# Hybrid transformer: two gated-attention blocks, then two layers mixing attention, convolution, recurrence

A Trainium2 kernel in Tile, and a series of changes to it. Each change is traced through the code, then its result is given.

The kernel streams weights from DRAM in chunks of two 1024-column halves; `high` and `low` split each half into an `F32R` part and a remainder on the scalar and vector engines, and `mm3` adds three matmul products into a PSUM accumulator. `Prog.run` walks the chunk list, queues each chunk's evacuation in `pending`, and emits it after the first half of the next chunk's matmuls, or before them if that chunk has a `need`. Generators such as `first_stats`, `ln_task` and `mix_lo` carry the remaining work and are advanced between matmuls; `need`, `after` and `drain` make a chunk or an evacuation wait until a named generator has left the task list. The residual stream `X` stays in SBUF as two tiles of eight slices each, with 16 meta columns in front of 256 tokens. Block 1 runs 16 attention groups and a second attention, then `layer(0)` and `layer(1)` run, and a final `resid` loop normalises `X` and stores it.

## The inputs

The reference program's inputs, by name, type and shape:

~~~text
x: float32 [1, 256, 2048]
a_norm: float32 [1, 2048]
a_w_in: float32 [1, 2048, 16384]
a_rel_bias: float32 [1, 32, 513]
a_w_out: float32 [1, 4096, 2048]
kv_norm: float32 [2048]
kv_w: float32 [2048, 8192]
f_w: float32 [2048, 32]
f_b: float32 [32]
b_norm: float32 [1, 2048]
b_w_in: float32 [1, 2048, 8192]
b_w_out: float32 [1, 4096, 2048]
final_norm: float32 [2048]
meta_tokens_2: float32 [16, 2048]
ln_in_g_2: float32 [2048]
ln_in_b_2: float32 [2048]
w_in_2: float32 [2, 2048, 5120]
conv_dw_w_2: float32 [2, 31, 512]
conv_dw_b_2: float32 [2, 512]
conv_ln_g_2: float32 [2, 512]
conv_ln_b_2: float32 [2, 512]
conv_pw_w_2: float32 [2, 512, 512]
conv_pw_b_2: float32 [2, 512]
attn_sinks_2: float32 [2, 16]
lru_conv_w_2: float32 [2, 4, 512]
lru_conv_b_2: float32 [2, 512]
lru_wa_2: float32 [2, 8, 64, 64]
lru_ba_2: float32 [2, 512]
lru_wx_2: float32 [2, 8, 64, 64]
lru_bx_2: float32 [2, 512]
lru_lambda_2: float32 [2, 512]
w_out_2: float32 [2, 2048, 2048]
ln_post_g_2: float32 [2, 2048]
ln_post_b_2: float32 [2, 2048]
~~~

## The kernel

This version passes the check below. Parts that the changes do not touch are left out, as marked.

~~~python
import math
from contextlib import ExitStack
import numpy as np
import concourse.bass as bass
import concourse.tile as tile
from concourse import mybir
from concourse._compat import with_exitstack
F32 = mybir.dt.float32
F32R = mybir.dt.float32r
AF = mybir.ActivationFunctionType
ALU = mybir.AluOpType
AX = mybir.AxisListType
PSUM = bass.MemoryType.PSUM
DRAM = bass.MemoryType.DRAM
P = 128
S = 256
NM = 16
L = S + NM
LW = L + 2
HS = 8 * LW
NFIRST = 16
NI = 3
TAB = 2 * L + 128 + 416 + 16
FILL = 2500.0
MID = 4
SQB = 3
BACK = 4000.0
KT = 16
DM = 2048
DI = 4096
NH = 32
SC_A = 128.0 ** -0.5
SC_2 = 64.0 ** -0.5
NEG = -1.0e30
LOOK = 3
RAWB = 5
ALPHA = 4.0 ** 0.25
N_CONV = 31
BACC = {"dynamic_dma_scratch_size": 1024}
_W = [("a_norm", 16), ("kv_norm", 16), ("b_norm", 16), ("final", 16), ("lng", 16), ("lnb", 16)]
# ... lines 41 to 44 left out
COL = {}
# ... lines 46 to 49 left out
NP_ = _n
class Estimate:
    SETS = {"Exp": "e", "Ln": "e", "Silu": "s", "Sigmoid": "g", "Sqrt": "q", "Tanh": "e"}
    def __init__(self):
        self.clk = {"pe": 0.0, "dve": 0.0, "act": 0.0, "dma": 0.0, "pool": 0.0}
        self.use, self.base, self.ring, self.act_set, self.done = {}, {}, {}, None, 0.0
# ... lines 56 to 65 left out
    def alloc(self, tag, bufs, t):
        r = self.ring.setdefault(tag, [])
        if len(r) >= bufs:
            self.base[t.tensor.name] = r[-bufs]
        r.append(t.tensor.name)
# ... lines 71 to 122 left out
    def __init__(self, est, eng, obj):
        self.est, self.eng, self.obj = est, eng, obj
# ... lines 125 to 136 left out
class Pool:
    def __init__(self, est, pool, bufs=1):
        self.est, self.pool, self.bufs = est, pool, bufs
    def tile(self, shape, dtype, tag=None, name=None, **k):
        t = self.pool.tile(shape, dtype, **({"tag": tag} if tag else {}), name=name, **k)
        self.est.alloc((id(self), tag or name), k.get("bufs", self.bufs), t)
        return t
class Chunk:
    def __init__(self, mm, begin=None, evac=None, spawn=(), need=(), after=()):
        self.mm, self.begin, self.evac = mm, begin, evac
        self.spawn, self.need, self.after = spawn, need, after
class Prog:
    def __init__(self, nc, est, lanes, wstream, raw, hl):
        self.nc, self.est, self.ws, self.raw, self.hl = nc, est, wstream, raw, hl
        self.V, self.SA = lanes
        self.chunks, self.tasks, self.pending = [], [], []
        self.rawt, self.ht, self.loaded = {}, {}, 0
        self.ready, self.said, self.forced, self.later = {}, {}, False, []
    def add(self, c):
        self.chunks.append(c)
    def load(self, i):
        ci, h = divmod(i, 2)
        if ci >= len(self.chunks):
            return
        t = self.raw.tile([P, 1024], F32, tag="raw", name=f"raw{i}")
        self.nc.sync.dma_start(out=t, in_=self.ws[ci][:, 1024 * h:1024 * h + 1024])
        self.rawt[i] = t
    def ahead(self, i):
        while self.loaded <= i:
            self.load(self.loaded)
            self.loaded += 1
    def high(self, i):
        if i < 2 * len(self.chunks):
            self.ahead(i)
            self.ht[i] = [self.hl.tile([P, 1024], F32R, tag="wh", name=f"wh{i}", bufs=LOOK + 2)]
            self.SA.copy(out=self.ht[i][0], in_=self.rawt[i])
    def low(self, i):
        if i < 2 * len(self.chunks):
            Lo = self.hl.tile([P, 1024], F32R, tag="wl", name=f"wl{i}", bufs=LOOK + 1)
            self.V.tensor_tensor(out=Lo, in0=self.rawt.pop(i), in1=self.ht[i][0].bitcast(F32), op=ALU.subtract)
            self.ht[i].append(Lo)
            self.ahead(i + RAWB)
    def defer(self, f):
        self.later.append(f)
    def spawn(self, g):
        self.tasks.append(g)
        self.ready[g] = self.est.done
        return g
    def advance(self, g):
# ... lines 186 to 193 left out
        return said
    def step(self, force=False):
        clk = self.est.clk
        late = []
        for g in list(self.tasks):
            if self.said.get(g) == "fill":
                late.append(g)
                continue
            if force or (self.ready.get(g, 0.0) <= clk["pe"] and max(clk["dve"], clk["act"]) < clk["pe"] + BACK):
                self.advance(g)
        for g in late:
# ... lines 205 to 207 left out
    def force(self):
        self.forced = True
        self.step(True)
        self.forced = False
    def drain(self, names):
        n, named = 0, lambda: [g for g in self.tasks if g.gi_code.co_name in names]
        while named():
            e0 = dict(self.est.clk)
            for g in named():
                while g in self.tasks and self.advance(g) == "fill":
                    pass
            if e0 == self.est.clk:
                self.force()
            n += 1
            assert n < 2000, names
    def run(self):
        for i in range(LOOK + 1):
            self.prepare(i)
            self.high(i)
            if i < LOOK:
                self.low(i)
        for i in range(2 * len(self.chunks)):
            ci, h = divmod(i, 2)
            c = self.chunks[ci]
            self.high(i + LOOK + 1)
            self.low(i + LOOK)
            if h == 0:
                if c.need:
                    self.flush()
                    self.drain(c.need)
                if c.begin:
                    c.begin()
            H, Lo = self.ht.pop(i)
            c.mm(h, H, Lo)
            self.flush()
            self.step()
            if h == 1:
                if c.evac:
                    self.pending.append(lambda c=c: (self.drain(c.after), c.evac()))
                for g in c.spawn:
                    self.pending.append(lambda g=g: self.spawn(g()))
        self.flush()
        self.forced = True
        while self.tasks:
            self.step(True)
    def flush(self):
        todo, self.pending, self.later = self.pending + self.later, [], []
        self.est.done = 0.0
        for e in todo:
            e()
@with_exitstack
def hybrid_kernel(ctx: ExitStack, tc: tile.TileContext, A: dict, stop=None, dump=None):
    nc = tc.nc
    ctx.enter_context(tc.manual_schedule())
    const = ctx.enter_context(tc.tile_pool(name="const", bufs=1))
    slot = ctx.enter_context(tc.tile_pool(name="slot", bufs=1))
    rawp = ctx.enter_context(tc.tile_pool(name="rawp", bufs=RAWB))
    hlp = ctx.enter_context(tc.tile_pool(name="hlp", bufs=LOOK + 1))
    com = ctx.enter_context(tc.tile_pool(name="com", bufs=1))
    scope = ctx.enter_context(ExitStack())
    wk = scope.enter_context(tc.tile_pool(name="wk", bufs=1))
    pacc = ctx.enter_context(tc.tile_pool(name="pacc", bufs=3, space=PSUM))
    ps2 = scope.enter_context(tc.tile_pool(name="ps2", bufs=2, space=PSUM))
    ps1 = scope.enter_context(tc.tile_pool(name="ps1", bufs=1, space=PSUM))
    dram = ctx.enter_context(tc.tile_pool(name="dram", bufs=1, space=DRAM))
    est = Estimate()
    V, SA, TE, GP = (Lane(est, e, o) for e, o in (("dve", nc.vector), ("act", nc.scalar), ("pe", nc.tensor), ("pool", nc.gpsimd)))
    const, slot, com, wk, ps1 = (Pool(est, p) for p in (const, slot, com, wk, ps1))
    hlp, pacc, ps2 = Pool(est, hlp, LOOK + 1), Pool(est, pacc, 3), Pool(est, ps2, 2)
    prog = Prog(nc, est, (V, SA), A["wstream"], rawp, hlp)
    pv = const.tile([P, NP_], F32, name="pv")
    def new(tag, name, dt=F32R):
        return [slot.tile([P, 8, LW], dt, tag=tag + c, name=name + c) for c in "ab"]
    def tk(b, kt, c0=0, c1=S):
        return b[kt // 8][:, kt % 8, c0:c1]
    X = new("s0", "X", F32)
    nc.sync.dma_start(out=pv, in_=A["pvec"])
    def x_load(k0):
        nc.sync.dma_start(out=X[k0 // 8][:, k0 % 8:k0 % 8 + 4, NM:L], in_=A["xT"][:, k0:k0 + 4])
    x_load(0)
    ones = const.tile([P, P], F32, name="ones")
    V.memset(ones, 1.0)
    ident = const.tile([P, P], F32, name="ident")
    eps = const.tile([P, 2], F32, name="eps")
    V.memset(eps[:, 0:1], 1e-6)
    V.memset(eps[:, 1:2], 1e-5)
    SA.activation(out=ident[:, 0:1], in_=ones[:, 0:1], func=AF.Copy)
    fb = const.tile([32, 1], F32, name="fb")
    def late_consts():
        nc.sync.dma_start(out=ident, in_=A["ident"])
        nc.sync.dma_start(out=fb, in_=A["f_b"])
    def par(name, i, n=1):
        c = COL[name][0] + i
        return pv[:, c:c + n]
    st = {}
    def mm3(acc, H, Lo, j, mH, mL, first, last):
        w = slice(128 * j, 128 * j + 128)
        TE.matmul(acc, H[:, w], mH, start=first, stop=False)
        TE.matmul(acc, H[:, w], mL, start=False, stop=False)
        TE.matmul(acc, Lo[:, w], mH, start=False, stop=last)
    def fchunk(src, evac, n=S, c0=0, kt0=0, first=True, last=True, key="acc", tiles=16, **kw):
        def begin():
            if first:
                st[key] = pacc.tile([P, 512], F32, tag="acc", name="acc")
        def mm(h, H, Lo):
            a = st[key][:, :n]
            for j in range(8):
                kt = kt0 + 8 * h + j
                mH, mL = src(kt)
                mm3(a, H, Lo, j, mH, mL, first and h == 0 and j == 0, last and h == 1 and j == 7)
                if j < 7 and j % MID == MID - 1:
                    prog.step()
        def ev():
            evac(st_acc.pop())
        st_acc = []
        def mm_(h, H, Lo):
            mm(h, H, Lo)
            if h == 1 and last:
                st_acc.append(st[key])
        prog.add(Chunk(mm_, begin, ev if last else None, **kw))
    def pair(tH, tL, c0, n):
        return lambda kt: (tk(tH, kt, c0, c0 + n), tk(tL, kt, c0, c0 + n))
    def vchunk(half, tH, tL, evac, **kw):
        def begin():
            if half == 0:
                st["v0"] = pacc.tile([P, 512], F32, tag="acc", name="accv0")
                st["v1"] = pacc.tile([P, 512], F32, tag="acc", name="accv1")
        def mm(h, H, Lo):
            for j in range(4):
                kt = 8 * half + 4 * h + j
                w = slice(256 * j, 256 * j + 256)
                f, l = kt == 0, kt == 15
                for t in range(2):
                    a = st[f"v{t}"][:, :256]
                    sH = tk(tH, kt, 128 * t, 128 * t + 128)
                    sL = tk(tL, kt, 128 * t, 128 * t + 128)
                    TE.matmul(a, sH, H[:, w], start=f, stop=False)
                    TE.matmul(a, sH, Lo[:, w], start=False, stop=False)
                    TE.matmul(a, sL, H[:, w], start=False, stop=l)
        prog.add(Chunk(mm, begin, (lambda: evac(st["v0"], st["v1"])) if half == 1 else None, **kw))
    ssum = com.tile([P, L], F32, tag="ssum", name="ssum")
    def sq_acc(x, first, c0=NM, to=None):
        to = ssum if to is None else to
        if first:
            SA.activation(out=to[:, c0:], in_=x, func=AF.Square)
            return
        t = com.tile([P, L], F32, tag="sq", name="sq", bufs=SQB)
        SA.activation(out=t[:, c0:], in_=x, func=AF.Square)
        V.tensor_tensor(out=to[:, c0:], in0=to[:, c0:], in1=t[:, c0:], op=ALU.add)
    def sq_acc2(x, first, c0, to):
        if first:
            SA.activation(out=to[:, c0:], in_=x, func=AF.Square)
            return lambda: None
        t = com.tile([P, L], F32, tag="sq", name="sq", bufs=SQB)
        SA.activation(out=t[:, c0:], in_=x, func=AF.Square)
        return lambda: V.tensor_tensor(out=to[:, c0:], in0=to[:, c0:], in1=t[:, c0:], op=ALU.add)
    rs_b = wk.tile([P, S], F32, tag="rs_b", name="rs_b")
    rs_c = wk.tile([P, 2], F32, tag="rs_c", name="rs_c")
    def rms_stats():
        ps = ps2.tile([P, 512], F32, tag="s", name="ps_st")
        TE.matmul(ps[:, :S], ones, ssum[:, NM:], start=True, stop=True)
        for t in range(2):
            TE.matmul(ps[:, S + t:S + t + 1], ssum[:, NM + 128 * t:NM + 128 * t + 128], ones[:, 0:1], start=True, stop=True)
        yield
        SA.activation(out=rs_b, in_=ps[:, :S], func=AF.Sqrt, scale=1.0 / DM, bias=eps[:, 0:1])
        SA.activation(out=rs_c, in_=ps[:, S:S + 2], func=AF.Sqrt, scale=1.0 / DM, bias=eps[:, 0:1])
        V.reciprocal(out=rs_b, in_=rs_b)
        V.reciprocal(out=rs_c, in_=rs_c)
    def gsplit(name, kt, x, h, lo):
        g = par(name, kt)
        SA.activation(out=h, in_=x, func=AF.Copy, scale=g)
        V.scalar_tensor_tensor(out=lo, in0=x, scalar=g, in1=h.bitcast(F32), op0=ALU.mult, op1=ALU.subtract)
    hA = new("s1", "hAH"), new("s2", "hAL")
    def prepare(i):
        if i == 0:
            prog.ahead(0)
            for k0 in (4, 8, 12):
                x_load(k0)
                if k0 == 4:
                    prog.ahead(1)
            prog.ahead(2)
            late_consts()
        for kt in range(*((0, 4), (4, 8), (8, 16))[i]) if i < 3 else ():
            gsplit("a_norm", kt, tk(X, kt, NM, L), tk(hA[0], kt), tk(hA[1], kt))
    prog.prepare = prepare
    def first_stats():
        sq = new("s3", "xsq", F32)
        part = [ssum[:, NM:], com.tile([P, L], F32, tag="sq", name="ssum1", bufs=SQB)[:, NM:]]
        for c in range(2):
            SA.activation(out=sq[c][:, :, NM:L], in_=X[c][:, :, NM:L], func=AF.Square)
            yield
            V.tensor_reduce(out=part[c], in_=sq[c][:, :, NM:L].rearrange("p k t -> p t k"), axis=AX.X, op=ALU.add)
        V.tensor_tensor(out=part[0], in0=part[0], in1=part[1], op=ALU.add)
        yield
        yield from rms_stats()
    cur = {}
    def evq(i, scale):
        def f(acc):
            if i == 0:
                cur["q"] = wk.tile([P, 2, S], F32, tag="q", name="q")
            V.scalar_tensor_tensor(out=cur["q"][:, i], in0=acc[:, :S], scalar=scale, in1=rs_b, op0=ALU.mult, op1=ALU.mult)
        return f
    def evk(i, key):
        def f(acc):
            if i == 0:
                cur[key] = wk.tile([P, 2, S], F32, tag=key, name=key)
            V.tensor_tensor(out=cur[key][:, i], in0=acc[:, :S], in1=rs_b, op=ALU.mult)
        return f
    def evv(a0, a1):
        cur["v"] = wk.tile([P, 2, S], F32, tag="v", name="v")
        SA.activation(out=cur["v"][:, 0], in_=a0[:, :S], func=AF.Copy, scale=rs_c[:, 0:1])
        SA.activation(out=cur["v"][:, 1], in_=a1[:, :S], func=AF.Copy, scale=rs_c[:, 1:2])
    def scores(i):
        q, k = cur["q"], cur["k"]
        s = ps2.tile([P, 512], F32, tag="s", name="s")
        TE.matmul(s[:, 0:128], q[:, i, 0:128], k[:, i, 0:128], start=True, stop=True)
        TE.matmul(s[:, 128:384], q[:, i, 128:256], k[:, i, :], start=True, stop=True)
        return s
    def softmax(s, add0, add1, op):
        e = wk.tile([P, 384], F32, tag="e", name="e", bufs=2)
        m = wk.tile([P, 6], F32, tag="m", name="m", bufs=4)
# ... lines 429 to 437 left out
    def transposes(e):
        t = ps1.tile([P, 512], F32, tag="t", name="t")
        for b in range(3):
            TE.transpose(t[:, 128 * b:128 * b + 128], e[:, 128 * b:128 * b + 128], ident)
        return t
    def pt_evac(t):
        pt = wk.tile([P, 384], F32, tag="pt", name="pt", bufs=2)
        SA.copy(out=pt, in_=t[:, :384])
        return pt
    def pv_mm(i, pt, v):
        o = ps2.tile([P, 512], F32, tag="o", name="o")
        d = slice(128 * i, 128 * i + 128)
        TE.matmul(o[:, 0:256], v[:, 0, d], pt[:, 0:256], start=True, stop=False)
        TE.matmul(o[:, 128:256], v[:, 1, d], pt[:, 256:384], start=False, stop=True)
        return o
    def bias_load(g):
        b = wk.tile([P, 2, S], F32, tag="bias", name="bias", bufs=2)
# ... lines 455 to 460 left out
    def att_a(g):
        def att_task():
            b = cur.pop("bias")
            if g + 1 < 16:
                cur["bias"] = bias_load(g + 1)
            s0 = scores(0)
            yield
            e0 = softmax(s0, b[:, 0, 127::-1], b[:, 0, 255::-1], ALU.add)
            yield
            s1 = scores(1)
            t0 = transposes(e0)
            yield
            pt0 = pt_evac(t0)
            e1 = softmax(s1, b[:, 1, 127::-1], b[:, 1, 255::-1], ALU.add)
            yield
            t1 = transposes(e1)
            yield
            pt1 = pt_evac(t1)
            v = cur["v"]
            o = [pv_mm(0, pt0, v), pv_mm(1, pt1, v)]
            cur["o"] = o
        return att_task
    def gate_a(g):
        def gate_task():
# ... lines 485 to 494 left out
            for i in range(2):
                kt = (2 * g + i) % 16
                V.tensor_tensor(out=gt[:, i], in0=o[i][:, :S], in1=gt[:, i], op=ALU.mult)
                SA.copy(out=tk(H, kt), in_=gt[:, i])
                V.tensor_tensor(out=tk(Lo, kt), in0=gt[:, i], in1=tk(H, kt).bitcast(F32), op=ALU.subtract)
        return gate_task
    combm = com.tile([P, NM], F32, tag="combm", name="combm")
    def meta_task():
        mt = wk.tile([P, KT, NM], F32, tag="dec", name="mt", bufs=2)
        nc.sync.dma_start(out=mt, in_=A["meta"])
        for _ in range(4):
            yield
        r = wk.tile([P, 2, NM], F32, tag="mr", name="mr")
        V.tensor_reduce(out=r[:, 0], in_=mt.rearrange("p k t -> p t k"), axis=AX.X, op=ALU.add)
        ps = ps1.tile([P, 512], F32, tag="t", name="ps_m")
        TE.matmul(ps[:, 0:NM], ones, r[:, 0], start=True, stop=True)
        yield
        SA.activation(out=r[:, 0], in_=ps[:, 0:NM], func=AF.Copy, scale=1.0 / DM)
        V.tensor_tensor(out=mt, in0=mt, in1=r[:, 0:1].to_broadcast([P, KT, NM]), op=ALU.subtract)
        for c in range(2):
            SA.copy(out=X[c][:, :, 0:NM], in_=mt[:, 8 * c:8 * c + 8])
        SA.activation(out=mt, in_=mt, func=AF.Square)
        yield
        V.tensor_reduce(out=r[:, 1], in_=mt.rearrange("p k t -> p t k"), axis=AX.X, op=ALU.add)
        ps = ps1.tile([P, 512], F32, tag="t", name="ps_m2")
        TE.matmul(ps[:, 0:NM], ones, r[:, 1], start=True, stop=True)
        yield
        SA.activation(out=combm, in_=ps[:, 0:NM], func=AF.Sqrt, scale=1.0 / DM, bias=eps[:, 1:2])
        V.reciprocal(out=combm, in_=combm)
    cur["bias"] = bias_load(0)
    st["fs"] = prog.spawn(first_stats())
    for g in range(16):
        mv = pair(hA[0], hA[1], 0, S)
        fchunk(mv, evq(0, SC_A))
        fchunk(mv, evq(1, SC_A))
        fchunk(mv, evk(0, "k"))
        if g == 0:
            first = [c.evac for c in prog.chunks]
            for c in prog.chunks[:2]:
                c.evac, c.begin = None, lambda: st.update(acc=ps2.tile([P, 512], F32, tag="o", name="acc0"))
            prog.chunks[2].evac, prog.chunks[2].after = (lambda: [e() for e in first]), ("first_stats",)
        fchunk(mv, evk(1, "k"), spawn=[att_a(g)] + ([meta_task] if g == 1 else []))
        vchunk(0, hA[0], hA[1], evv)
        vchunk(1, hA[0], hA[1], evv)
        fchunk(mv, evk(0, "g"))
        fchunk(mv, evk(1, "g"), spawn=[gate_a(g)])
    def ogsrc(kt):
        H, Lo = og[kt // 16]
        return tk(H, kt % 16), tk(Lo, kt % 16)
    hkv = [], []
    hb = [], []
    def ev_x1(m):
        def f(acc):
            x = tk(X, m, NM, L)
            V.tensor_tensor(out=x, in0=acc[:, :S], in1=x, op=ALU.add)
            if m == 0:
                hkv[0].extend(new("s1", "hkvH"))
                hkv[1].extend(new("s2", "hkvL"))
            gsplit("kv_norm", m, x, tk(hkv[0], m), tk(hkv[1], m))
            sq_acc(x, m == 0)
        return f
    for m in range(0, 16, 2):
        for i in range(2):
            fchunk(ogsrc, None, last=False, key=f"acc{i}")
        for i in range(2):
            fchunk(ogsrc, ev_x1(m + i), kt0=16, first=False, key=f"acc{i}", need=("gate_task", "att_task") if m + i == 0 else (),
                   spawn=[rms_stats] if m + i == 15 else [])
    if stop == "A":
        prog.run()
        for c in range(2):
            nc.sync.dma_start(out=dump[:, 8 * c:8 * c + 8], in_=X[c][:, :, NM:L])
        return
    def hb_task():
# ... lines 568 to 573 left out
    cumd = dram.tile([NH, S], F32, name="cumd")
    cumq = wk.tile([P, 2, NH], F32, tag="cumq", name="cumq")
    def ev_f(acc):
        z = wk.tile([32, S], F32, tag="f0", name="fz")
        V.tensor_tensor(out=z, in0=acc[0:32, :S], in1=rs_b[0:32], op=ALU.mult)
        cur["z"] = z
    def f_task():
        z = cur.pop("z")
        V.tensor_scalar(out=z, in0=z, scalar1=fb, scalar2=None, op0=ALU.add)
        y = wk.tile([32, S], F32, tag="f1", name="fy")
        u = wk.tile([32, S], F32, tag="f2", name="fu")
        w = wk.tile([32, S], F32, tag="f3", name="fw")
# ... lines 586 to 595 left out
        t = ps1.tile([P, 512], F32, tag="t", name="tq")
# ... lines 597 to 608 left out
    def cum_load(g):
        t = wk.tile([P, 2, S], F32, tag="bias", name="cb", bufs=2)
        nc.sync.dma_start(out=t, in_=cumd[2 * g:2 * g + 2, :].partition_broadcast(P))
        return t
    cmask = wk.tile([P, S], F32, tag="cmask", name="cmask")
    def att_b(g):
        def att_task():
# ... lines 616 to 619 left out
            for i in range(2):
                x = wk.tile([P, 384], F32, tag="dec", name="dec", bufs=2)
# ... lines 622 to 666 left out
    def cm_load():
        nc.sync.dma_start(out=cmask, in_=A["cmask"])
        yield
# ... lines 670 to 681 left out
    def ogbsrc(kt):
        H, Lo = ogb[kt // 16]
        return tk(H, kt % 16), tk(Lo, kt % 16)
    banks = [0.0] * 5
    def get():
        while not (banks and (prog.forced or min(banks) <= est.clk["pe"])):
            yield
        return bank()
    def bank():
        t = banks.pop(banks.index(min(banks)))
        b = B2["ps"].tile([P, 512], F32, tag="g", name="bank")
        est.use[b.tensor.name] = [(0, P, 0, 512, t, True, "")]
        return b
    def take():
        while not banks:
            prog.force()
        return bank()
    def put(b):
        banks.append(est.last)
    def wide(ap, n):
        return ap.unsqueeze(1).to_broadcast([P, n, ap.shape[-1]])
    B2 = {}
    sumd = com.tile([P, L], F32, tag="sumd", name="sumd")
    shift = com.tile([P, L], F32, tag="shift", name="shift")
    def open_block2():
        scope.close()
        B2["ps"] = ctx.enter_context(tc.tile_pool(name="psg", bufs=5, space=PSUM))
        w = Pool(est, ctx.enter_context(tc.tile_pool(name="wk2", bufs=1)))
        B2["wk"] = w
        tb = w.tile([P, TAB], F32, tag="tabs", name="tabs")
        nc.sync.dma_start(out=tb, in_=A["tabs"])
        B2["C"], B2["Sn"], B2["R"] = tb[:, 0:L], tb[:, L:2 * L], tb[:, 2 * L:2 * L + 128]
        B2["mask"] = tb[:, 2 * L + 128:2 * L + 544]
        B2["mm"] = tb[0:64, 2 * L + 544:2 * L + 560]
        B2["sx2"] = w.tile([P, L], F32, tag="agt", name="sx2", bufs=4)
        B2["vpad"] = w.tile([P, 4, 32], F32, tag="vpad", name="vpad")
        V.memset(B2["vpad"], 0.0)
        B2["vm"] = w.tile([P, 4, 256], F32, tag="vm", name="vm")
        V.memset(B2["vm"], 0.0)
        B2["ptm"] = w.tile([P, 2, 64], F32, tag="ptm", name="ptm")
        V.memset(B2["ptm"], 0.0)
    def boundary(gname, bname, c0, first, move, slots=None):
        S_ = {"todo": [], "c": False, "late": []}
        n = L - c0
        def shift_task():
            b = yield from get()
            TE.matmul(b[:, :n], ones, shift[:, c0:], start=True, stop=True)
            yield
            SA.activation(out=shift[:, c0:], in_=b[:, :n], func=AF.Copy, scale=1.0 / 512)
            put(b)
            S_["c"] = True
        def fin(m):
            x = tk(X, m, c0, L)
            if first:
                V.scalar_tensor_tensor(out=x, in0=x, scalar=par("final", m), in1=shift[:, c0:], op0=ALU.mult, op1=ALU.subtract)
            else:
                V.tensor_tensor(out=x, in0=x, in1=shift[:, c0:], op=ALU.subtract)
            if move:
                y, h, lo, g = tk(X, m, 0, L), tk(B2["hH"], m, 0, L), tk(B2["hL"], m, 0, L), par(gname, m)
                SA.activation(out=h, in_=y, func=AF.Copy, scale=g)
                S_["late"].append(lambda: V.scalar_tensor_tensor(out=lo, in0=y, scalar=g, in1=h.bitcast(F32), op0=ALU.mult, op1=ALU.subtract))
            S_["late"].append(sq_acc2(x, m == 0, c0, ssum))
            if m == 0:
                SA.copy(out=sumd[:, c0:], in_=x)
            else:
                S_["late"].append(lambda: V.tensor_tensor(out=sumd[:, c0:], in0=sumd[:, c0:], in1=x, op=ALU.add))
        def run_late():
            for f in S_["late"]:
                f()
            S_["late"] = []
# ... lines 752 to 786 left out
    def ln_stats(c0, first):
        def ln_task():
            n = L - c0
            b1 = yield from get()
            TE.matmul(b1[:, :n], ones, ssum[:, c0:], start=True, stop=True)
            b2 = yield from get()
            TE.matmul(b2[:, :n], ones, sumd[:, c0:], start=True, stop=True)
            b3 = None
            if first:
                b3 = yield from get()
                TE.matmul(b3[:, :n], ones, B2["sx2"][:, c0:], start=True, stop=True)
            yield
            comb = com.tile([P, L], F32, tag="comb", name="comb")
            nb = com.tile([P, L], F32, tag="nb", name="nb")
            c, b = comb[:, c0:], nb[:, c0:]
            SA.activation(out=b, in_=b2[:, :n], func=AF.Copy, scale=1.0 / DM)
            V.tensor_tensor(out=c, in0=b, in1=b, op=ALU.mult)
            V.scalar_tensor_tensor(out=c, in0=b1[:, :n], scalar=1.0 / DM, in1=c, op0=ALU.mult, op1=ALU.subtract)
            V.tensor_scalar(out=c, in0=c, scalar1=0.0, scalar2=None, op0=ALU.max)
            if first:
                r = shift[:, c0:]
                SA.activation(out=r, in_=b3[:, :n], func=AF.Sqrt, scale=1.0 / DM, bias=eps[:, 0:1])
                V.reciprocal(out=r, in_=r)
                V.tensor_tensor(out=c, in0=c, in1=r, op=ALU.mult)
                V.tensor_tensor(out=c, in0=c, in1=r, op=ALU.mult)
            SA.activation(out=c, in_=c, func=AF.Sqrt, scale=1.0, bias=eps[:, 1:2])
            V.reciprocal(out=c, in_=c)
            if first:
                V.tensor_tensor(out=c, in0=c, in1=r, op=ALU.mult)
                put(b3)
                V.tensor_copy(out=comb[:, 0:NM], in_=combm)
                V.memset(nb[:, 0:NM], 0.0)
            V.scalar_tensor_tensor(out=b, in0=b, scalar=-1.0, in1=c, op0=ALU.mult, op1=ALU.mult)
            put(b1)
            put(b2)
            B2["comb"], B2["nb"] = comb, nb
        return ln_task
    def resid(m, ab, gsc, bsc, c0):
        x = tk(X, m, c0, L)
        V.tensor_tensor(out=x, in0=x, in1=ab[0][:, c0:], op=ALU.mult)
        V.tensor_tensor(out=x, in0=x, in1=ab[1][:, c0:], op=ALU.add)
        SA.activation(out=x, in_=x, func=AF.Identity, scale=gsc, bias=bsc)
    def ev_x2(m):
        post = post_in
        def f(acc):
            if m == 0:
                open_block2()
            x = tk(X, m, NM, L)
            V.tensor_tensor(out=x, in0=acc[:, :S], in1=x, op=ALU.add)
            post(m)
# ... lines 837 to 844 left out
    if stop == "B":
        prog.run()
        return
    def hsrc(c0):
        return lambda kt: (tk(B2["hH"], kt, c0, LW), tk(B2["hL"], kt, c0, LW))
    def carve(ap, off, n, w=L):
        return ap[:, off:off + n * w].rearrange("p (t n) -> p t n", n=w)
    def layer(l):
        cq = 0 if l == 0 else NM
        nq = L - cq
        T = {}
        F = {}
        def flag(f):
            F[f] = est.done
        def wait(*fs):
            while not all(f in F and (prog.forced or F[f] <= est.clk["pe"]) for f in fs):
                yield
        gin, bin_ = (("lng", "lnb") if l == 0 else ("pg0", "pb0"))
        sd, sn = (("s5", "s6"), ("s2", "s3")) if l == 0 else (("s2", "s3"), ("s5", "s6"))
        def ev(c0, dst, func=AF.Identity, then=None):
            n = L - c0
            def f(acc):
                comb, nb = T["ab"]
                w2 = B2["wk"].tile([P, 2], F32, tag="w2", name="w2", bufs=3)
                t = B2["wk"].tile([P, L], F32, tag="evt", name="evt", bufs=2)
                V.tensor_tensor(out=t[:, c0:], in0=acc[:, :n], in1=comb[:, c0:], op=ALU.mult)
                V.tensor_copy(out=w2, in_=acc[:, n:n + 2])
                V.scalar_tensor_tensor(out=t[:, c0:], in0=nb[:, c0:], scalar=w2[:, 0:1], in1=t[:, c0:], op0=ALU.mult, op1=ALU.add)
                SA.activation(out=dst(), in_=t[:, c0:], func=func, bias=w2[:, 1:2], scale=1.0)
                if then:
                    then()
            return f
        def ev1(c0, dst, func=AF.Identity, then=None):
            def f(acc):
                SA.activation(out=dst(), in_=acc[:, :L - c0], func=func)
                if then:
                    then()
            return f
        def half(tag, name):
            return slot.tile([P, HS], F32, tag=tag, name=name)
        def begin_layer():
# ... lines 886 to 895 left out
            T["k"] = B2["wk"].tile([P, 2, L], F32, tag="k", name="k")
            T["vt"] = B2["wk"].tile([P, 2, 256], F32, tag="vt", name="vt")
# ... lines 898 to 926 left out
        def glu(i):
            def then():
                cv, sg = T["cv"], T["sg"]
                def f():
                    V.tensor_tensor(out=T["cpad"][:, i, 30:], in0=cv, in1=sg, op=ALU.mult)
                    flag(("c", i))
                prog.defer(f)
            return then
        def cv_dst():
            T["cv"] = B2["wk"].tile([P, L], F32, tag="cv", name="cv", bufs=2)
            return T["cv"]
        def sg_dst():
            T["sg"] = B2["wk"].tile([P, L], F32, tag="sg", name="sg")
            return T["sg"]
        def conv_task():
# ... lines 942 to 953 left out
            sm = B2["wk"].tile([P, L], F32, tag="csm", name="csm")[:, :nq]
# ... lines 955 to 979 left out
            ca = slot.tile([P, 8, LW], F32R, tag="s1b", name="ca")
# ... lines 981 to 985 left out
        def silu_cg():
            SA.activation(out=T["cg"][:, :, cq:], in_=T["cg"][:, :, cq:], func=AF.Silu)
# ... lines 988 to 994 left out
            def e():
                for i, a in acc:
                    y = T["cg"][:, i, cq:]
                    V.scalar_tensor_tensor(out=y, in0=a[:, :nq], scalar=par(f"pwb{l}", i), in1=y, op0=ALU.add, op1=ALU.mult)
                    put(a)
            prog.pending.append(e)
        def rot(x, c0, name):
            def rot_task():
# ... lines 1003 to 1005 left out
                t = B2["wk"].tile([P, L], F32, tag="rt", name="rt", bufs=2)[:, c0:]
# ... lines 1007 to 1032 left out
        def att(p):
            def att2_task():
                yield from wait(*[("q", 4 * p + h) for h in range(4)], ("k", p), "v", *(["sc0"] if p else []))
                q, k, w = T["q"], T["k"], B2["wk"]
                m = w.tile([P, 2, 2, 4], F32, tag="am", name="am")
                nm = w.tile([P, 2, 2, 4], F32, tag="anm", name="anm")
                dn = w.tile([P, 2, 2, 4], F32, tag="adn", name="adn")
                es = w.tile([P, 2, 2, 4], F32, tag="aes", name="aes")
# ... lines 1041 to 1079 left out
                def pt_evac(bk):
                    t = w.tile([P, 512], F32, tag="pts", name="pts", bufs=3)
                    SA.copy(out=t, in_=bk)
                    put(bk)
                    return t
# ... lines 1085 to 1089 left out
                pmt = w.tile([P, 512], F32, tag="pmt", name="pmt")
# ... lines 1091 to 1128 left out
        def meta_queries(p):
            q, k, w = T["q"], T["k"], B2["wk"]
            qm = w.tile([P, 64], F32, tag="qm", name="qm")
# ... lines 1132 to 1140 left out
            e = w.tile([64, 2, NM], F32, tag="me", name="me")
            z = w.tile([64, 4, 2], F32, tag="mz", name="mz")
# ... lines 1143 to 1177 left out
        def lru_prep_task():
            z = B2["wk"].tile([P, 5, 4], F32, tag="cl", name="cl")
# ... lines 1180 to 1189 left out
        def lru_task():
# ... lines 1191 to 1231 left out
            yield
            yield from wait("rg")
            V.tensor_tensor(out=T["rg"][:, :, cq:], in0=xr[:, :, cq:], in1=T["rg"][:, :, cq:], op=ALU.mult)
            flag("lru")
        def silu_rg():
            SA.activation(out=T["rg"][:, :, cq:], in_=T["rg"][:, :, cq:], func=AF.Silu)
            flag("rg")
        def hsplit(src, dst, kt0, n=4):
            h, lo = (T[d][:, kt0:kt0 + n, :nq] if len(src.shape) == 3 else T[d][:, kt0, :nq] for d in dst)
            SA.copy(out=h, in_=src)
            yield
            V.tensor_tensor(out=lo, in0=src, in1=h.bitcast(F32), op=ALU.subtract)
        def ag_dst(t):
            while t > 3 and ("mix", t - 4) not in F:
                prog.force()
            T["ag", t] = B2["wk"].tile([P, L], F32, tag="agt", name="agt", bufs=4)
            return T["ag", t][:, cq:]
        def mix_att(t, dst, kt):
            yield from wait(f"attm{t // 4}", ("ag", t))
            a = T["q"][:, t, cq:]
            V.tensor_tensor(out=a, in0=a, in1=T["ag", t][:, cq:], op=ALU.mult)
            flag(("mix", t))
            yield from hsplit(a, dst, kt)
        def mix_tiles(pair):
            for k, tag in pair:
                T[k] = slot.tile([P, 8, LW], F32R, tag=tag, name="mix" + k)
        def mix_lo():
            yield from wait("lru")
            mix_tiles((("H0", sd[0] + "a"), ("L0", sd[0] + "b")))
            yield from hsplit(T["rg"][:, :, cq:], ("H0", "L0"), 0)
            yield
            for t in range(4):
                yield from mix_att(t, ("H0", "L0"), 4 + t)
                yield
        def mix_hi():
            yield from wait("sc1")
            mix_tiles((("H1", sd[1] + "a"), ("L1", sd[1] + "b")))
            for t in range(4):
                yield from mix_att(4 + t, ("H1", "L1"), t)
                yield
            yield from wait("pw")
            for i in range(2):
                yield from hsplit(T["cg"][:, 2 * i:2 * i + 2, cq:], ("H1", "L1"), 4 + 2 * i, 2)
        def hs(kt):
            return tk(T["hH"], kt, 0, L), tk(T["hL"], kt, 0, L)
        def hq(kt):
            return tk(T["hH"], kt, cq, L), tk(T["hL"], kt, cq, L)
        mark = lambda f: (lambda: flag(f))
        first_chunk = len(prog.chunks)
        def pchunk(c0, dst, func=AF.Identity, then=None, **kw):
            k = len(prog.chunks) - first_chunk
            if k < NFIRST:
                fchunk(hsrc(c0), ev(c0, dst, func, then), n=LW - c0, **kw)
            else:
                kw["need"] = ("norm_task",) if k == NFIRST else ()
                fchunk(hs if c0 == 0 else hq, ev1(c0, dst, func, then), n=L - c0, **kw)
                if k == NFIRST:
                    c = prog.chunks[-1]
                    bg = c.begin
                    c.begin = lambda: (bg(), begin_scratch())
        for i in range(4):
            pchunk(0, cv_dst, after=("ln_task",) if i == 0 else (), spawn=[norm_task, lru_prep_task, conv_task] if i == 0 else [])
            pchunk(0, sg_dst, AF.Sigmoid, glu(i))
        b0 = prog.chunks[first_chunk]
        ev0 = b0.evac
        b0.evac = lambda: (begin_layer(), ev0())
        for j in range(2):
            pchunk(0, lambda j=j: T["k"][:, j], spawn=[lambda j=j: rot(T["k"][:, j], 0, ("k", j))()])
        for j in range(2):
            pchunk(0, lambda j=j: T["vf"][:, j], spawn=[v_task] if j == 1 else [])
        for t in range(8):
            pchunk(cq, lambda t=t: T["q"][:, t, cq:],
                   spawn=[lambda t=t: rot(T["q"][:, t], cq, ("q", t))()] + ([att(t // 4)] if t % 4 == 3 else []))
        for i in range(4):
            pchunk(0, lambda i=i: T["rpad"][:, i, 3:], then=mark(("rx", i)), spawn=[lru_task] if i == 0 else [])
        for i in range(4):
            pchunk(cq, lambda i=i: T["rg"][:, i, cq:], then=silu_rg if i == 3 else None)
        for i in range(4):
            pchunk(cq, lambda i=i: T["cg"][:, i, cq:], then=silu_cg if i == 3 else None)
        for t in range(8):
            pchunk(cq, lambda t=t: ag_dst(t), AF.Silu, then=mark(("ag", t)), spawn=[mix_lo, mix_hi] if t == 0 else [])
        post = boundary(f"pg{l}", f"pb{l}", cq, False, l == 0, ("s2", "s3"))
        def ev_o(m):
            def f(acc):
                x = tk(X, m, cq, L)
                V.scalar_tensor_tensor(out=x, in0=x, scalar=ALPHA, in1=acc[:, :nq], op0=ALU.mult, op1=ALU.add)
                post(m)
            return f
        def msrc(kt):
            return T["H%d" % (kt // 8)][:, kt % 8, :nq], T["L%d" % (kt // 8)][:, kt % 8, :nq]
        two = {}
        def two_mm(m0, hh):
            def mm(h, H, Lo):
                m = m0 + h
                if hh == 0:
                    two[m] = pacc.tile([P, 512], F32, tag="acc", name="acct") if m < 3 else take()
                for j in range(8):
                    mH, mL = msrc(8 * hh + j)
                    mm3(two[m][:, :nq], H, Lo, j, mH, mL, hh == 0 and j == 0, hh == 1 and j == 7)
            return mm
        def two_ev(m0):
            def f():
                for m in (m0, m0 + 1):
                    ev_o(m)(two[m])
                    if m > 2:
                        put(two[m])
            return f
        for i in range(NI):
            if i == NI - 1:
                prog.add(Chunk(pw_mm, need=("conv_task",), evac=lambda: flag("pw")))
            prog.add(Chunk(two_mm(2 * i, 0), need=("mix_lo",) if i == 0 else ()))
        for i in range(NI):
            prog.add(Chunk(two_mm(2 * i, 1), need=("mix_hi",) if i == 0 else (), evac=two_ev(2 * i)))
        for m in range(2 * NI, 16):
            fchunk(msrc, ev_o(m), n=nq, spawn=[ln_stats(cq, False)] if m == 15 else [])
    layer(0)
    layer(1)
    prog.run()
    ab = B2["comb"], B2["nb"]
    for m in range(16):
        resid(m, ab, par("pg1", m), par("pb1", m), NM)
        if m % 4 == 3:
            nc.sync.dma_start(out=A["out"][:, m - 3:m + 1], in_=X[m // 8][:, m % 8 - 3:m % 8 + 1, NM:L])
def consts():
    f = np.float32
    i = np.arange(128)
    c = {"ident": np.eye(128, dtype=np.float32)}
    m = np.zeros((128, 256), np.float32)
    m[:, 128:] = np.where(i[None, :] > i[:, None], np.float32(-NEG), np.float32(0.0))
# ... lines 1361 to 1380 left out
    return c
def pack(w, k0, c0, nk=16, nc_=128):
    b = w[k0:k0 + 128 * nk, c0:c0 + nc_].reshape(nk, 128, nc_).transpose(1, 0, 2)
    return b.reshape(128, nk * nc_)
# ... lines 1385 to 1444 left out
    def vec(v):
        return v.reshape(-1, 128).T
    pv = np.zeros((128, NP_), np.float32)
    def put(name, x):
        c, n = COL[name]
        pv[:, c:c + n] = x
# ... lines 1451 to 1476 left out
def kernel(**inputs):
# ... lines 1478 to 1481 left out
    A = {k[3:]: nc.dram_tensor(k, v.shape, mybir.dt.from_np(v.dtype), kind="ExternalInput").ap() for k, v in arrays.items()}
    A["out"] = nc.dram_tensor("out", (P, KT, S), F32, kind="ExternalOutput").ap()
# ... lines 1484 to 1489 left out
~~~

## The check

Each version is built for the chip and then run in the instruction-level simulator with its race detector on. The run must end, and the outputs must be finite and agree with the reference within bounds. A version can fail by a data race (a PSUM bank conflict among them), a semaphore race, a deadlock, NaN or inf, wrong values, a read of memory that it has not written, or a refusal by the build. The simulator fills memory that was never written with NaN and refuses most reads of bytes that still belong to an earlier tile. Tile gives a tile its slot at its first write; tiles of one tag take their slots in the order in which the code first writes them, while other ready work may be reordered; a deadlock over slots is found when the kernel is built.

## Change 1, to the kernel above

~~~diff
--- before.py
+++ after.py
@@ -222,7 +222,6 @@
             assert n < 2000, names
     def run(self):
         for i in range(LOOK + 1):
-            self.prepare(i)
             self.high(i)
             if i < LOOK:
                 self.low(i)
@@ -281,17 +280,16 @@
     def tk(b, kt, c0=0, c1=S):
         return b[kt // 8][:, kt % 8, c0:c1]
     X = new("s0", "X", F32)
-    nc.sync.dma_start(out=pv, in_=A["pvec"])
-    def x_load(k0):
+    for k0 in range(0, KT, 4):
         nc.sync.dma_start(out=X[k0 // 8][:, k0 % 8:k0 % 8 + 4, NM:L], in_=A["xT"][:, k0:k0 + 4])
-    x_load(0)
+        if k0 == 0:
+            nc.sync.dma_start(out=pv, in_=A["pvec"])
     ones = const.tile([P, P], F32, name="ones")
     V.memset(ones, 1.0)
     ident = const.tile([P, P], F32, name="ident")
     eps = const.tile([P, 2], F32, name="eps")
     V.memset(eps[:, 0:1], 1e-6)
     V.memset(eps[:, 1:2], 1e-5)
-    SA.activation(out=ident[:, 0:1], in_=ones[:, 0:1], func=AF.Copy)
     fb = const.tile([32, 1], F32, name="fb")
     def late_consts():
         nc.sync.dma_start(out=ident, in_=A["ident"])
@@ -378,27 +376,14 @@
         SA.activation(out=h, in_=x, func=AF.Copy, scale=g)
         V.scalar_tensor_tensor(out=lo, in0=x, scalar=g, in1=h.bitcast(F32), op0=ALU.mult, op1=ALU.subtract)
     hA = new("s1", "hAH"), new("s2", "hAL")
-    def prepare(i):
-        if i == 0:
-            prog.ahead(0)
-            for k0 in (4, 8, 12):
-                x_load(k0)
-                if k0 == 4:
-                    prog.ahead(1)
-            prog.ahead(2)
-            late_consts()
-        for kt in range(*((0, 4), (4, 8), (8, 16))[i]) if i < 3 else ():
-            gsplit("a_norm", kt, tk(X, kt, NM, L), tk(hA[0], kt), tk(hA[1], kt))
-    prog.prepare = prepare
+    for kt in range(KT):
+        gsplit("a_norm", kt, tk(X, kt, NM, L), tk(hA[0], kt), tk(hA[1], kt))
+    late_consts()
     def first_stats():
-        sq = new("s3", "xsq", F32)
-        part = [ssum[:, NM:], com.tile([P, L], F32, tag="sq", name="ssum1", bufs=SQB)[:, NM:]]
-        for c in range(2):
-            SA.activation(out=sq[c][:, :, NM:L], in_=X[c][:, :, NM:L], func=AF.Square)
-            yield
-            V.tensor_reduce(out=part[c], in_=sq[c][:, :, NM:L].rearrange("p k t -> p t k"), axis=AX.X, op=ALU.add)
-        V.tensor_tensor(out=part[0], in0=part[0], in1=part[1], op=ALU.add)
-        yield
+        for kt in range(KT):
+            sq_acc(tk(X, kt, NM, L), kt == 0)
+            if kt % 6 == 5:
+                yield
         yield from rms_stats()
     cur = {}
     def evq(i, scale):
@@ -525,14 +510,9 @@
     st["fs"] = prog.spawn(first_stats())
     for g in range(16):
         mv = pair(hA[0], hA[1], 0, S)
-        fchunk(mv, evq(0, SC_A))
+        fchunk(mv, evq(0, SC_A), after=("first_stats",))
         fchunk(mv, evq(1, SC_A))
         fchunk(mv, evk(0, "k"))
-        if g == 0:
-            first = [c.evac for c in prog.chunks]
-            for c in prog.chunks[:2]:
-                c.evac, c.begin = None, lambda: st.update(acc=ps2.tile([P, 512], F32, tag="o", name="acc0"))
-            prog.chunks[2].evac, prog.chunks[2].after = (lambda: [e() for e in first]), ("first_stats",)
         fchunk(mv, evk(1, "k"), spawn=[att_a(g)] + ([meta_task] if g == 1 else []))
         vchunk(0, hA[0], hA[1], evv)
         vchunk(1, hA[0], hA[1], evv)
@@ -1272,6 +1252,7 @@
             yield from wait("pw")
             for i in range(2):
                 yield from hsplit(T["cg"][:, 2 * i:2 * i + 2, cq:], ("H1", "L1"), 4 + 2 * i, 2)
+        ds = hsrc(0)
         def hs(kt):
             return tk(T["hH"], kt, 0, L), tk(T["hL"], kt, 0, L)
         def hq(kt):
@@ -1281,7 +1262,7 @@
         def pchunk(c0, dst, func=AF.Identity, then=None, **kw):
             k = len(prog.chunks) - first_chunk
             if k < NFIRST:
-                fchunk(hsrc(c0), ev(c0, dst, func, then), n=LW - c0, **kw)
+                fchunk(ds, ev(c0, dst, func, then), n=LW, **kw)
             else:
                 kw["need"] = ("norm_task",) if k == NFIRST else ()
                 fchunk(hs if c0 == 0 else hq, ev1(c0, dst, func, then), n=L - c0, **kw)
~~~

The change issues all `X` loads and `a_norm` splits ahead of `run`, computes the first statistics with `sq_acc`, returns the first accumulators to `pacc`, and feeds early `pchunk` chunks from `hsrc(0)` at width `LW`. Two things are to be checked: whether each first-block evacuation runs after `rs_b` is written, and whether the columns `ev` reads from `acc` match those `ds` streams for every `c0`.

`first_stats` is spawned before `run`, sums the squares of all 16 `kt` slices into `ssum[:, NM:]`, and ends through `rms_stats`, which writes `rs_b` with `V.reciprocal(out=rs_b, in_=rs_b)`. Chunk 0 carries `after=("first_stats",)`, and its pending entry is `(self.drain(c.after), c.evac())`. `drain` repeats `while named()`, so the first `evq(0, SC_A)` is emitted behind the reciprocal, and the later evacuations queue behind it. This place holds.

`hsrc(0)` streams columns 0 to 273: 272 meta and token columns, then the two columns that `ev` copies into `w2`. `ev` reads `acc[:, :n]` and `acc[:, n:n + 2]` with `n = L - c0`. In `layer(0)`, `cq` is 0 and both ranges fit.

In `layer(1)`, `cq` is 16. Eight convolution, two `k` and two `v` chunks come first, so `q` tiles 0 to 3 are chunks 12 to 15, below `NFIRST`. There `n` is 256: columns 0 to 255 are scaled by `comb[:, 16:]` and stored as columns 16 to 271, and `w2` takes token columns 256 and 257 instead of 272 and 273. Four query tiles are finite but wrong, and so is the output.

Verdict: it gives wrong values.

Result: the version gave wrong values.

~~~text
output 0 (1, 256, 2048): relative error 4.157e-02 (under 2e-2 is asked for); farthest at (0, 67, 1467): 0.9222533106803894 for 0.6919472813606262
~~~

## Change 2, to the kernel above

~~~diff
--- before.py
+++ after.py
@@ -527,12 +527,10 @@
         mv = pair(hA[0], hA[1], 0, S)
         fchunk(mv, evq(0, SC_A))
         fchunk(mv, evq(1, SC_A))
+        if g == 0:
+            c0, c1 = prog.chunks
+            c1.evac, c1.after, c0.evac = (lambda a=c0.evac, b=c1.evac: (a(), b())), ("first_stats",), None
         fchunk(mv, evk(0, "k"))
-        if g == 0:
-            first = [c.evac for c in prog.chunks]
-            for c in prog.chunks[:2]:
-                c.evac, c.begin = None, lambda: st.update(acc=ps2.tile([P, 512], F32, tag="o", name="acc0"))
-            prog.chunks[2].evac, prog.chunks[2].after = (lambda: [e() for e in first]), ("first_stats",)
         fchunk(mv, evk(1, "k"), spawn=[att_a(g)] + ([meta_task] if g == 1 else []))
         vchunk(0, hA[0], hA[1], evv)
         vchunk(1, hA[0], hA[1], evv)
@@ -1343,7 +1341,7 @@
         for i in range(NI):
             prog.add(Chunk(two_mm(2 * i, 1), need=("mix_hi",) if i == 0 else (), evac=two_ev(2 * i)))
         for m in range(2 * NI, 16):
-            fchunk(msrc, ev_o(m), n=nq, spawn=[ln_stats(cq, False)] if m == 15 else [])
+            fchunk(msrc, ev_o(m), n=nq, spawn=[ln_stats(cq, False)] if m == 15 and l == 0 else [])
     layer(0)
     layer(1)
     prog.run()
~~~

The change evacuates the first two accumulators together after the second chunk, keeping them in `pacc`, and spawns the closing `ln_stats` only for `l == 0`. Two things are to be checked: whether `pacc` has a free slot for each `acc` tile while the first evacuation is held, and whether `B2["comb"]` and `B2["nb"]` hold the statistics of the final `X` when the last `resid` calls read them.

`pacc` has 3 buffers of tag `acc`. The right side of the new assignment binds `a=c0.evac` before `c0.evac` becomes `None`, so chunk 1 evacuates both tiles. Its pending entry is emitted by the `self.flush()` that follows chunk 2's first half, after `drain(("first_stats",))`. Up to then chunks 0, 1 and 2 hold one tile each, three in three slots; chunk 3 takes its slot after two have been read. This place holds.

`ln_task` ends with `B2["comb"], B2["nb"] = comb, nb`, computed from `ssum` and `sumd`. The last chunk, `m == 15`, now spawns it only when `l == 0`; in `layer(1)` the list is empty.

`layer(1)` still changes `X`: `ev_o` stores `ALPHA` times `x` plus `acc` into every slice. After `prog.run()`, `ab = B2["comb"], B2["nb"]` picks up the tiles of `layer(0)`. They are written over all 272 columns, so nothing is refused, but the 16 `resid` calls scale and shift the final `X` by the inverse deviation and mean of an earlier `X`. The stored output is wrong.

Verdict: it gives wrong values.

Result: the version gave wrong values.

~~~text
output 0 (1, 256, 2048): relative error 6.856e-01 (under 2e-2 is asked for); farthest at (0, 139, 699): -1.238491177558899 for -4.435297966003418
~~~

## Change 3, to the kernel above

~~~diff
--- before.py
+++ after.py
@@ -527,12 +527,10 @@
         mv = pair(hA[0], hA[1], 0, S)
         fchunk(mv, evq(0, SC_A))
         fchunk(mv, evq(1, SC_A))
+        if g == 0:
+            c0, c1 = prog.chunks
+            c1.evac, c1.after, c0.evac = (lambda a=c0.evac, b=c1.evac: (a(), b())), ("first_stats",), None
         fchunk(mv, evk(0, "k"))
-        if g == 0:
-            first = [c.evac for c in prog.chunks]
-            for c in prog.chunks[:2]:
-                c.evac, c.begin = None, lambda: st.update(acc=ps2.tile([P, 512], F32, tag="o", name="acc0"))
-            prog.chunks[2].evac, prog.chunks[2].after = (lambda: [e() for e in first]), ("first_stats",)
         fchunk(mv, evk(1, "k"), spawn=[att_a(g)] + ([meta_task] if g == 1 else []))
         vchunk(0, hA[0], hA[1], evv)
         vchunk(1, hA[0], hA[1], evv)
@@ -1258,7 +1256,7 @@
         def mix_lo():
             yield from wait("lru")
             mix_tiles((("H0", sd[0] + "a"), ("L0", sd[0] + "b")))
-            yield from hsplit(T["rg"][:, :, cq:], ("H0", "L0"), 0)
+            hsplit(T["rg"][:, :, cq:], ("H0", "L0"), 0)
             yield
             for t in range(4):
                 yield from mix_att(t, ("H0", "L0"), 4 + t)
@@ -1271,7 +1269,8 @@
                 yield
             yield from wait("pw")
             for i in range(2):
-                yield from hsplit(T["cg"][:, 2 * i:2 * i + 2, cq:], ("H1", "L1"), 4 + 2 * i, 2)
+                hsplit(T["cg"][:, 2 * i:2 * i + 2, cq:], ("H1", "L1"), 4 + 2 * i, 2)
+        ds = hsrc(0)
         def hs(kt):
             return tk(T["hH"], kt, 0, L), tk(T["hL"], kt, 0, L)
         def hq(kt):
@@ -1281,7 +1280,7 @@
         def pchunk(c0, dst, func=AF.Identity, then=None, **kw):
             k = len(prog.chunks) - first_chunk
             if k < NFIRST:
-                fchunk(hsrc(c0), ev(c0, dst, func, then), n=LW - c0, **kw)
+                fchunk(ds, ev(c0, dst, func, then), n=LW, **kw)
             else:
                 kw["need"] = ("norm_task",) if k == NFIRST else ()
                 fchunk(hs if c0 == 0 else hq, ev1(c0, dst, func, then), n=L - c0, **kw)
~~~

The change evacuates the first two accumulators together, calls `hsplit` without `yield from` in `mix_lo` and `mix_hi`, and feeds early `pchunk` chunks from `hsrc(0)` at width `LW`. Two things are to be checked: whether every slice of `H0`, `L0`, `H1` and `L1` that `msrc` returns has been written, and whether the columns `ev` reads from `acc` match those `ds` streams for every `c0`.

`hsplit` contains a `yield`, so calling it only builds a generator; its `SA.copy` and `V.tensor_tensor` are never issued unless something iterates it. In `mix_lo` the bare call was the one meant to write slices 0 to 3 of `H0` and `L0`. The following `yield from mix_att(t, ("H0", "L0"), 4 + t)` writes slices 4 to 7 only, and that is also where the tile `mixH0` gets its slot.

`two_mm(0, 0)` has `need=("mix_lo",)`, but draining `mix_lo` adds no writes to slices 0 to 3. With `hh == 0` its first product asks for `msrc(0)`, and `mm3` reads `T["H0"][:, 0, :nq]`: 272 columns, in `layer(0)`, that were never written in this tile. The slot there holds what it held before the tile took it, and the simulator refuses the read.

Slices 4 to 7 of `H1` and `L1` have the same fault, but are read later, with `hh == 1`. `ds` at width `LW` is a further fault: in `layer(1)`, `ev` with `c0` 16 reads columns 0 to 257 of a 274-column stream. That gives wrong values only, after `layer(0)` has already stopped.

Verdict: it reads memory that it has not written, or goes out of bounds.

Result: the version read memory that it had not written, or went out of bounds.

~~~text
RuntimeError: Attempt to read data for sbuf tensor mixH0_25333 (id: 2746) accessed memory that's potentially conflicting with
  - scrA_23575 (line 141, id: 2597)
~~~

## Change 4, to the kernel above

~~~diff
--- before.py
+++ after.py
@@ -222,7 +222,6 @@
             assert n < 2000, names
     def run(self):
         for i in range(LOOK + 1):
-            self.prepare(i)
             self.high(i)
             if i < LOOK:
                 self.low(i)
@@ -291,7 +290,6 @@
     eps = const.tile([P, 2], F32, name="eps")
     V.memset(eps[:, 0:1], 1e-6)
     V.memset(eps[:, 1:2], 1e-5)
-    SA.activation(out=ident[:, 0:1], in_=ones[:, 0:1], func=AF.Copy)
     fb = const.tile([32, 1], F32, name="fb")
     def late_consts():
         nc.sync.dma_start(out=ident, in_=A["ident"])
@@ -378,27 +376,14 @@
         SA.activation(out=h, in_=x, func=AF.Copy, scale=g)
         V.scalar_tensor_tensor(out=lo, in0=x, scalar=g, in1=h.bitcast(F32), op0=ALU.mult, op1=ALU.subtract)
     hA = new("s1", "hAH"), new("s2", "hAL")
-    def prepare(i):
-        if i == 0:
-            prog.ahead(0)
-            for k0 in (4, 8, 12):
-                x_load(k0)
-                if k0 == 4:
-                    prog.ahead(1)
-            prog.ahead(2)
-            late_consts()
-        for kt in range(*((0, 4), (4, 8), (8, 16))[i]) if i < 3 else ():
-            gsplit("a_norm", kt, tk(X, kt, NM, L), tk(hA[0], kt), tk(hA[1], kt))
-    prog.prepare = prepare
+    for kt in range(KT):
+        gsplit("a_norm", kt, tk(X, kt, NM, L), tk(hA[0], kt), tk(hA[1], kt))
+    late_consts()
     def first_stats():
-        sq = new("s3", "xsq", F32)
-        part = [ssum[:, NM:], com.tile([P, L], F32, tag="sq", name="ssum1", bufs=SQB)[:, NM:]]
-        for c in range(2):
-            SA.activation(out=sq[c][:, :, NM:L], in_=X[c][:, :, NM:L], func=AF.Square)
-            yield
-            V.tensor_reduce(out=part[c], in_=sq[c][:, :, NM:L].rearrange("p k t -> p t k"), axis=AX.X, op=ALU.add)
-        V.tensor_tensor(out=part[0], in0=part[0], in1=part[1], op=ALU.add)
-        yield
+        for kt in range(KT):
+            sq_acc(tk(X, kt, NM, L), kt == 0)
+            if kt % 6 == 5:
+                yield
         yield from rms_stats()
     cur = {}
     def evq(i, scale):
@@ -525,14 +510,9 @@
     st["fs"] = prog.spawn(first_stats())
     for g in range(16):
         mv = pair(hA[0], hA[1], 0, S)
-        fchunk(mv, evq(0, SC_A))
+        fchunk(mv, evq(0, SC_A), after=("first_stats",))
         fchunk(mv, evq(1, SC_A))
         fchunk(mv, evk(0, "k"))
-        if g == 0:
-            first = [c.evac for c in prog.chunks]
-            for c in prog.chunks[:2]:
-                c.evac, c.begin = None, lambda: st.update(acc=ps2.tile([P, 512], F32, tag="o", name="acc0"))
-            prog.chunks[2].evac, prog.chunks[2].after = (lambda: [e() for e in first]), ("first_stats",)
         fchunk(mv, evk(1, "k"), spawn=[att_a(g)] + ([meta_task] if g == 1 else []))
         vchunk(0, hA[0], hA[1], evv)
         vchunk(1, hA[0], hA[1], evv)
@@ -1272,6 +1252,7 @@
             yield from wait("pw")
             for i in range(2):
                 yield from hsplit(T["cg"][:, 2 * i:2 * i + 2, cq:], ("H1", "L1"), 4 + 2 * i, 2)
+        ds = hsrc(0)
         def hs(kt):
             return tk(T["hH"], kt, 0, L), tk(T["hL"], kt, 0, L)
         def hq(kt):
@@ -1281,7 +1262,7 @@
         def pchunk(c0, dst, func=AF.Identity, then=None, **kw):
             k = len(prog.chunks) - first_chunk
             if k < NFIRST:
-                fchunk(hsrc(c0), ev(c0, dst, func, then), n=LW - c0, **kw)
+                fchunk(ds, ev(c0, dst, func, then), n=LW, **kw)
             else:
                 kw["need"] = ("norm_task",) if k == NFIRST else ()
                 fchunk(hs if c0 == 0 else hq, ev1(c0, dst, func, then), n=L - c0, **kw)
~~~

The change removes `prepare`, issues all `a_norm` splits ahead of `run`, computes the first statistics with `sq_acc`, and feeds early `pchunk` chunks from `hsrc(0)` at width `LW`. Two things are to be checked: whether every `kt` slice of `X` is loaded by a DMA before `gsplit` reads it, and whether the columns `ev` reads from `acc` match those `ds` streams for every `c0`.

`x_load(k0)` loads four slices, `X[k0 // 8][:, k0 % 8:k0 % 8 + 4, NM:L]`. The calls for 4, 8 and 12 stood inside `prepare`, which the diff deletes whole; the line `x_load(0)` remains. So one DMA writes slices 0 to 3 of `X[0]`, while the new loop `for kt in range(KT)` calls `gsplit` on all 16.

At `kt` 4, `tk(X, 4, NM, L)` is `X[0][:, 4, 16:272]`. `gsplit` reads it with `SA.activation(out=h, in_=x, func=AF.Copy, scale=g)` and again in `V.scalar_tensor_tensor`. The two `X` tiles are the first made in `slot`, so no earlier data lies there, and `meta_task` writes only columns 0 to 15, from group 1 on. The activation reads memory never written, in the `a` half of `X`, before `run` has issued any matmul.

The second place is faulty too: in `layer(1)`, `ev` with `c0` 16 takes `acc[:, :256]` and columns 256 and 257 from a stream that starts at column 0 and is 274 wide. That chunk lies far behind the refused read of `X`.

Verdict: it reads memory that it has not written, or goes out of bounds.

Result: the version read memory that it had not written, or went out of bounds.

~~~text
RuntimeError: Attempt to read data for sbuf tensor Xa_87 (id: 7) accessed memory that's uninitialized
~~~
